# A change to a kernel

A Trainium2 kernel in Tile for eight cores. Each change is traced through the code before it is run; then its result is given, and at the end why.

## The inputs

From the reference program:

~~~python
D_MODEL = 1024
BATCH = 1
SEQ = 128
DEPTH = 2
DEC_BATCH = 1
DEC_SEQ = 256
PAST_LEN = 128
GRID_W = 64
N_MIXERS = 2
N_CONV_LAYERS = (DEPTH + 1) // 2
N_DN_LAYERS = DEPTH // 2
D_FF = 2816
CONV_WIDTH = 31
DN_HEADS = 8
DN_DK = 128
DN_DV = 128
DN_QK = DN_HEADS * DN_DK
DN_VD = DN_HEADS * DN_DV
DN_PROJ = 2 * DN_QK + 2 * DN_VD + 4 * DN_HEADS
DN_SHORT_CONV = 3
DN_CHUNK = 64
N_MOD = 9
DEEPNORM_ALPHA = (2.0 * DEPTH) ** 0.25
DEEPNORM_BETA = (8.0 * DEPTH) ** -0.25
LN_EPS = 1e-5
kernel_name = "hybrid_conv_deltanet_flow_step"
_drawn_inputs = setup_float32
def setup_float32(seed: int = 0) -> dict:
    key = jax.random.key(0)
    ks = jax.random.split(key, 32)
    f32 = jnp.float32
    nrm = lambda i, shape, s: jax.random.normal(ks[i], shape, f32) * s
    d = D_MODEL
    dt = jnp.exp(jax.random.uniform(ks[24], (N_DN_LAYERS, 2, DN_HEADS), f32, np.log(1e-3), np.log(1e-1)))
    return {
        "x_prompt": nrm(0, (BATCH, SEQ, d), 1.0),
        "x_sample": nrm(1, (DEC_BATCH, DEC_SEQ, d), 1.0),
        "state_delta": nrm(2, (DEC_BATCH, N_DN_LAYERS, 2, DN_HEADS, DN_DK, DN_DV), 0.3),
        "c": nrm(3, (DEC_BATCH, d), 1.0),
        "c_ctx": nrm(4, (d,), 1.0),
        "w_mod": nrm(5, (DEPTH, d, N_MOD * d), 0.5 * d ** -0.5),
        "b_mod": nrm(6, (DEPTH, N_MOD * d), 0.02),
        "ln_g": 1.0 + nrm(7, (DEPTH, 3, d), 0.02),
        "ln_b": nrm(8, (DEPTH, 3, d), 0.02),
        "ffn_w_in": nrm(9, (DEPTH, 2, d, 2 * D_FF), d ** -0.5),
        "ffn_w_out": nrm(10, (DEPTH, 2, D_FF, d), DEEPNORM_BETA * D_FF ** -0.5),
        "cv_w1": nrm(11, (N_CONV_LAYERS, d, 2 * d), d ** -0.5),
        "cv_b1": nrm(12, (N_CONV_LAYERS, 2 * d), 0.02),
        "cv_dw": nrm(13, (N_CONV_LAYERS, CONV_WIDTH, d), CONV_WIDTH ** -0.5),
        "cv_dwb": nrm(14, (N_CONV_LAYERS, d), 0.02),
        "cv_ln_g": 1.0 + nrm(15, (N_CONV_LAYERS, d), 0.02),
        "cv_ln_b": nrm(16, (N_CONV_LAYERS, d), 0.02),
        "cv_w2": nrm(17, (N_CONV_LAYERS, d, d), DEEPNORM_BETA * d ** -0.5),
        "cv_b2": nrm(18, (N_CONV_LAYERS, d), 0.02),
        "dn_w_in": nrm(19, (N_DN_LAYERS, d, DN_PROJ), d ** -0.5),
        "dn_conv": nrm(20, (N_DN_LAYERS, DN_SHORT_CONV, 2 * DN_QK + DN_VD), DN_SHORT_CONV ** -0.5),
        "dn_a_log": jnp.log(jax.random.uniform(ks[21], (N_DN_LAYERS, 2, DN_HEADS), f32, 1.0, 16.0)),
        "dn_dt_bias": jnp.log(jnp.expm1(dt)),
        "dn_norm_g": 1.0 + nrm(22, (N_DN_LAYERS, DN_DV), 0.02),
        "dn_w_out": nrm(23, (N_DN_LAYERS, DN_VD, d), DEEPNORM_BETA * DN_VD ** -0.5),
    }
def setup_float32(seed=0):
    import zlib
    import numpy as np
    out = dict(_drawn_inputs(seed))
    spreads = {}
    factors = {'cv_b1': 8.0,
     'cv_dwb': 8.0,
     'cv_ln_g': 31.196,
     'cv_ln_b': 30.938,
     'cv_b2': 8.0,
     'dn_norm_g': 58.929}
    for name, (base, spread) in spreads.items():
        noise = np.random.default_rng([zlib.crc32(name.encode()), seed]).standard_normal(out[name].shape)
        drawn = base * np.exp(spread * noise) if base else spread * noise
        out[name] = __import__('jax').numpy.asarray(drawn.astype(out[name].dtype))
    for name, factor in factors.items():
        out[name] = (out[name] * factor).astype(out[name].dtype)
    return out
def setup_inputs():
    return {k: jnp.asarray(v).astype(jnp.bfloat16) for k, v in setup_float32(0).items()}
~~~

## The kernel

This version passes the check below. Parts that the changes do not touch are left out, as marked.

~~~python
import concourse.bass as bass
import concourse.tile as tile
from concourse import mybir
BF = mybir.dt.bfloat16
F32 = mybir.dt.float32
I32 = mybir.dt.int32
AF = mybir.ActivationFunctionType
ALU = mybir.AluOpType
A8 = ("core_a", "core_b", "hbm")
GROUPS = [list(range(8))]
ALPHA = 4.0 ** 0.25
EPS = 1e-5
KT = [(0, 128), (128, 128), (256, 96)]
def input_shard_spec():
    return {
        "x_prompt": (None, A8, None),
        "state_delta": (None, None, None, A8, None, None),
        "ffn_w_out": (None, None, A8, None),
        "cv_dw": (None, None, A8),
        "cv_dwb": (None, A8),
        "cv_w2": (None, A8, None),
        "dn_w_out": (None, A8, None),
    }
def kernel(tc, ins, outs):
# ... lines 25 to 30 left out
    with es:
        cp = es.enter_context(tc.tile_pool(name="const", bufs=1))
        wp = es.enter_context(tc.tile_pool(name="wts", bufs=1))
        ap = es.enter_context(tc.tile_pool(name="act", bufs=1))
        sp = es.enter_context(tc.tile_pool(name="small", bufs=4))
        wm_es = contextlib.ExitStack()
        wmp = wm_es.enter_context(tc.tile_pool(name="wm", bufs=1))
        ps_ff = es.enter_context(tc.tile_pool(name="psff", bufs=2, space=bass.MemoryType.PSUM))
        ps_wo = es.enter_context(tc.tile_pool(name="pswo", bufs=2, space=bass.MemoryType.PSUM))
        ps_rd = es.enter_context(tc.tile_pool(name="psrd", bufs=2, space=bass.MemoryType.PSUM))
        ps_dn = es.enter_context(tc.tile_pool(name="psdn", bufs=2, space=bass.MemoryType.PSUM))
        V, S, G, T = nc.vector, nc.scalar, nc.gpsimd, nc.tensor
        def tt(out, a, b, op, eng=None):
            return (eng or V).tensor_tensor(out=out, in0=a, in1=b, op=op)
        def mul(out, a, b, eng=None):
            return tt(out, a, b, ALU.mult, eng)
        def add(out, a, b, eng=None):
            return tt(out, a, b, ALU.add, eng)
        def ts(out, a, s1, op0, s2=None, op1=None, eng=None):
            kw = dict(out=out, in0=a, scalar1=s1, scalar2=s2, op0=op0)
            if op1 is not None:
                kw["op1"] = op1
            return (eng or V).tensor_scalar(**kw)
        def stt(out, a, s, b, op0, op1):
            return V.scalar_tensor_tensor(out=out, in0=a, scalar=s, in1=b, op0=op0, op1=op1)
        def rsqrt(v, n, tag):
            y = sp.tile([128, n], F32, name="rs_y" + tag, tag="rs_y" + tag, bufs=2)
            a = sp.tile([128, n], F32, name="rs_a" + tag, tag="rs_a" + tag)
            ts(y[:].bitcast(I32), v.bitcast(I32), -0.5, ALU.mult, 1597463007.0, ALU.add)
            for _ in range(2):
                mul(a[:], y[:], y[:])
                stt(a[:], a[:], -0.5, v, ALU.mult, ALU.mult)
                stt(y[:], a[:], 1.5, y[:], ALU.add, ALU.mult)
            return y
        def rsqrt_act(v, n, tag):
            y = sp.tile([128, n], F32, name="ra" + tag, tag="ra" + tag, bufs=2)
            tc.add_manual_dep(S.activation(y[:], v, AF.Ln).ins, loads[-1], NOSYNC, reason="table set")
            S.activation(y[:], y[:], AF.Exp, scale=-0.5)
            return y
        loads = []
        def load_tables(name):
            i = S.preload_act_table_set(name)
            tc.keep_in_program_order(i)
            loads.append(i.ins.name)
        LNEXP, TANH = "natural_log_exp_and_others", "exp_and_others"
        ln11 = []
        ones_f = cp.tile([128, 128], F32, name="ones_f")
        G.memset(ones_f[:], 1.0)
        idf = cp.tile([128, 128], F32, name="idf")
        G.affine_select(out=idf[:], in_=ones_f[:], pattern=[[-1, 128]], compare_op=ALU.is_equal, fill=0.0,
                        base=0, channel_multiplier=1)
        idb = cp.tile([128, 128], BF, name="idb")
        G.tensor_copy(out=idb[:], in_=idf[:])
        ones_b = cp.tile([128, 128], BF, name="ones_b")
        V.memset(ones_b[:], 1.0)
        r1024 = cp.tile([8, 1], F32, name="r1024")
        V.memset(r1024[:], 1.0 / 1024.0)
        warm = cp.tile([128, 1], F32, name="warm")
        onesd = cp.tile([128, 128], BF, name="onesd")
        V.memset(onesd[:], 1.0 / 1024.0)
        tri = cp.tile([128, 2, 128], F32, name="tri")
        negm = cp.tile([128, 2, 128], F32, name="negm")
        zero_f = cp.tile([128, 128], F32, name="zero_f")
# ... lines 94 to 98 left out
        blk = cp.tile([128, 128], BF, name="blk")
        t8 = cp.tile([128, 8, 16], F32, name="t8")
# ... lines 101 to 104 left out
        n2i = cp.tile([128, 128], BF, name="n2i")
        ts(n2i[:], idf[:], -2.0, ALU.mult)
        nid = cp.tile([128, 128], BF, name="nid")
        tt(nid[:], ones_b[:], idb[:], ALU.subtract)
        qks = cp.tile([128, 4], F32, name="qks")
# ... lines 110 to 112 left out
        def rows_tile(name, parts, eng=None):
            n = sum(p[1] for p in parts)
            rt = cp.tile([n, 128], BF, name=name)
            o = 0
            for src, k in parts:
                (eng or S.dma_start)(out=rt[o:o + k, :], in_=src)
                o += k
            return rt, n
        def rows_T(name, rt, n):
            ps = ps_dn.tile([128, 128], BF, name="psT", tag="dn")
            T.transpose(ps[:, 0:n], rt[:], idb[0:n, 0:n])
            ct = cp.tile([128, n], F32, name=name + "T")
            V.tensor_copy(out=ct[:], in_=ps[:, 0:n])
            return ct
        SYNC = mybir.DependencyInfo(mybir.DependencyClass.Sync, mybir.DependencyReason.DATA)
        NOSYNC = mybir.DependencyInfo(mybir.DependencyClass.NoSync, mybir.DependencyReason.DATA)
        wq = []
        depth = [8]
        def wdma(out, in_):
            i = nc.sync.dma_start(out=out, in_=in_)
            if len(wq) >= depth[0]:
                tc.add_manual_dep(i.ins, wq[-depth[0]].ins.name, SYNC, reason="weight queue depth")
            wq.append(i)
        def kp(ap2):
            return ap2.rearrange("(k p) n -> p k n", p=128)
# ... lines 138 to 141 left out
        xr = cp.tile([48, 1024], BF, name="xr")
        S.dma_start(out=xr[0:16, :], in_=ins["x_prompt"][0])
        S.activation(warm[:], ones_f[:, 0:1], AF.Silu)
        wmA = wmp.tile([128, 8, 256], BF, name="wmA")
# ... lines 146 to 150 left out
        def ln_rows(l):
            return rows_tile("rows_l%d" % l, [
                (ins["b_mod"][l].rearrange("(r p) -> r p", p=128), 72),
                (ins["ln_g"][l].rearrange("s (r p) -> (s r) p", p=128), 24),
                (ins["ln_b"][l].rearrange("s (r p) -> (s r) p", p=128), 24),
            ], wdma)
# ... lines 157 to 159 left out
        def load_ffn_in(l, j):
            w = wp.tile([128, 8, 2, 352], BF, name="wi%d%d" % (l, j), tag="wi", bufs=2)
            v = ins["ffn_w_in"][l, j].rearrange("(k p) (h n) -> k p h n", p=128, h=2)
            for k in range(8):
                wdma(w[:, k], v[k][:, :, ds(pid * 352, 352)])
                if held:
                    o, i = held.pop(0)
                    nc.sync.dma_start(out=o, in_=i)
            return w
        def load_ffn_out(l, j):
            w = wp.tile([128, 3, 1024], BF, name="wo%d%d" % (l, j), tag="wo", bufs=2)
            for k, (o, n) in enumerate(KT):
                wdma(w[0:n, k, :], ins["ffn_w_out"][l, j][o:o + n])
            return w
        w_in, w_out = {}, {}
        w_in[0, 0] = load_ffn_in(0, 0)
        wmB = wmp.tile([128, 8, 384], BF, name="wmB")
# ... lines 177 to 179 left out
        r2 = cp.tile([23, 128], BF, name="rows_2")
# ... lines 181 to 189 left out
        wmD = wmp.tile([128, 8, 512], BF, name="wmD")
# ... lines 191 to 199 left out
        cw1 = wp.tile([128, 8, 2, 128], BF, name="cw1")
# ... lines 201 to 204 left out
        cw2 = wp.tile([128, 1, 1024], BF, name="cw2")
        wdma(cw2[:, 0, :], ins["cv_w2"][0])
        w_in[0, 1] = load_ffn_in(0, 1)
        w_out[0, 1] = load_ffn_out(0, 1)
        lnrows.append(ln_rows(1))
        depth[0] = 2
        wmC = wmp.tile([128, 8, 1152], BF, name="wmC")
# ... lines 212 to 215 left out
        dwi = wp.tile([128, 8, 4, 128], BF, name="dwi")
# ... lines 217 to 220 left out
        selin = wp.tile([128, 36, 8], BF, name="selin")
# ... lines 222 to 224 left out
        s0 = wp.tile([128, 2, 128], BF, name="s0")
        wdma(s0[:], ins["state_delta"][0, 0].rearrange("d h k v -> k (d h) v"))
        dwo = wp.tile([128, 1, 1024], BF, name="dwo")
        wdma(dwo[:, 0, :], ins["dn_w_out"][0])
        w_in[1, 1] = load_ffn_in(1, 1)
        w_out[1, 1] = load_ffn_out(1, 1)
        def allgather(dst, src, stream, pat="R p f -> S p R f"):
            with tc.collective(replica_groups=GROUPS, shared_outs=[dst], sems=1, stream=stream) as cc:
                (r,) = cc.sems
                inc = cc.remote_dma_broadcast_einops(dst, src, remote_sem=r, repeat=pat)
                cc.wait_inc(r, inc, acquire=[dst])
        def alltoall(dst, src, stream):
            with tc.collective(replica_groups=GROUPS, shared_outs=[dst], sems=1, stream=stream) as cc:
                (r,) = cc.sems
                inc = cc.remote_dma_broadcast_einops(dst, src, remote_sem=r, rearrange="R p S f -> S p R f")
                cc.wait_inc(r, inc, acquire=[dst])
        events = {}
        clock = [0.0]
        def signal(name, lat=0.0):
            events[name] = clock[0] + lat
        def drive(procs):
            live = [[ready, prio, k, g, None] for k, (g, ready, prio) in enumerate(procs)]
            while live:
                best = None
                for p in live:
                    if p[4] is not None:
                        if p[4] not in events:
                            continue
                        p[0] = max(p[0], events[p[4]])
                        p[4] = None
                    key = (max(p[0], clock[0]), p[1], p[2])
                    if best is None or key < best[0]:
                        best = (key, p)
                p = best[1]
                start = max(p[0], clock[0])
                clock[0] = start
                try:
                    out = next(p[3])
                except StopIteration:
                    live.remove(p)
                    continue
                if isinstance(out, str):
                    p[4] = out
                    continue
                dur, lat, p[1] = out[:3]
                clock[0] = start + dur
                p[0] = clock[0] + lat
        ET = mybir.EngineType
        es.enter_context(tc.manual_schedule(engines={ET.PE}))
        condT = rows_T("cond", rc, nrc)
        sc = cp.tile([128, 8, 2], BF, name="sc")
        S.activation(sc[:].rearrange("p k c -> p c k"), condT[:].rearrange("p (c k) -> p c k", c=2), AF.Silu)
        M = [cp.tile([128, 72, 2], F32, name="M%d" % l) for l in range(2)]
        lnT = {}
        def mod_mm(mine, cols, blocks):
            n = len(blocks)
            ps = ps_rd.tile([128, 2 * n], F32, name="psm", tag="rd")
            for i, j in enumerate(blocks):
                for k in range(8):
                    T.matmul(ps[:, 2 * i:2 * i + 2], lhsT=cols(j, k), rhs=sc[:, k, :], start=k == 0, stop=k == 7)
            V.tensor_copy(out=mine[:, 2 * blocks[0]:2 * blocks[0] + 2 * n], in_=ps[:])
        def mod_tiles(name, nblk):
            return (cp.tile([128, 2 * nblk], F32, name=name + "_m"), cp.tile([128, 8, 2 * nblk], F32, name=name + "_e"))
        def mod_add(l, lo, nblk, ev):
            bT = lnT[l][:, lo:lo + 8 * nblk]
            tc.keep_in_program_order(
                add(M[l][:, lo:lo + 8 * nblk, :], ev[:].rearrange("p r (j c) -> p (r j) c", c=2),
                    bT.unsqueeze(2).broadcast_to([128, 8 * nblk, 2])))
        def mslot(l, s):
            return M[l][:, 8 * s:8 * s + 8, :]
# ... lines 295 to 297 left out
        psx = ps_dn.tile([128, 8, 48], BF, name="psx", tag="dn")
        for k in range(8):
            T.transpose(psx[:, k, :], xr[:, k * 128:(k + 1) * 128], idb[0:48, 0:48])
        xT = cp.tile([128, 8, 48], F32, name="xT")
# ... lines 302 to 304 left out
        sl1 = cp.tile([128, 8, 2], F32, name="sl1")
        ts(sl1[:], mslot(0, 1), 1.0, ALU.add)
        CH = [1, 2, 0]
        COND = [0, 1, 1]
        def bc(t, j):
            return t[:, :, COND[j]:COND[j] + 1].broadcast_to([128, 8, 16])
        def v3(t):
            return t[:].rearrange("p (k t) -> p k t", k=8)
        xa, hs, hg = {}, {}, {}
        def gather_h(j):
            hg[j] = ap.tile([128, 8, 128], BF, name="hg%d" % j, bufs=2)
            allgather(hg[j][:], hs[j][:], "c%d" % j)
        def hk(j, k):
            return hg[j][:, :, k * 16:(k + 1) * 16]
        for j in CH:
            hs[j] = ap.tile([128, 128], BF, name="hs%d" % j, bufs=2)
            tmp = sp.tile([128, 128], F32, name="h0t", tag="h0t")
# ... lines 322 to 324 left out
        for j in CH:
            xa[j] = ap.tile([128, 128], F32, name="xa%d" % j, bufs=2)
            V.tensor_scalar(out=v3(xa[j]), in0=xT[:, :, 16 * j:16 * j + 16], scalar1=ALPHA, scalar2=None, op0=ALU.mult)
        diag = wp.tile([128, 31, 128], BF, name="diag")
        dwT = rows_T("rows_dw", rdw, nrdw)
        for k in range(31):
            i = ts(diag[:, k, :], idb[:], dwT[:, k:k + 1], ALU.mult)
            tc.add_manual_dep(i.ins, last_h.ins.name, NOSYNC, reason="after the first gathers")
        GA, C = {}, {}
        SQ, EV = {}, []
        R2 = {}
        def gate_const(l, s):
            g = cp.tile([128, 8, 2], F32, name="gate%d%d" % (l, s))
            f = 1.0 if s == 1 else (0.5 if l == 0 else 0.25)
            ts(g[:], mslot(l, 3 * s + 2), f, ALU.mult)
            GA[l, s] = g
        def ln_const(l, s):
# ... lines 342 to 345 left out
            if (l, s) == (1, 2):
                C[l, s] = (None, None, gx, bx)
                return
            nl, ns = (l, s + 1) if s < 2 else (l + 1, 0)
            g1 = cp.tile([128, 8, 2], F32, name="g1_%d%d" % (l, s))
            b1 = cp.tile([128, 8, 2], F32, name="b1_%d%d" % (l, s))
            ga = cp.tile([128, 8, 2], F32, name="ga_%d%d" % (l, s))
            ba = cp.tile([128, 8, 2], F32, name="ba_%d%d" % (l, s))
# ... lines 354 to 360 left out
        P_R = 0.0
        def pf(j):
            return 1.0 + 0.1 * CH.index(j)
        def residual_ln(j, yr, l, s):
            ps = ps_rd.tile([128, 128], F32, name="psrd", tag="rd")
            for r in range(8):
                T.matmul(ps[:], lhsT=idb[:], rhs=yr[:, r, :], start=r == 0, stop=r == 7 and (l, s) != (0, 1))
            if (l, s) == (0, 1):
                T.matmul(ps[:], lhsT=idb[:], rhs=R2["b2x"][:].rearrange("p k t -> p (k t)"), start=False, stop=True)
            r = ap.tile([128, 128], F32, name="r%d" % j)
            mul(v3(r), ps[:].rearrange("p (k t) -> p k t", k=8), bc(GA[l, s], j))
            add(r[:], r[:], xa[j][:])
            rs = ap.tile([128, 2, 128], BF, name="rs%d" % j)
            SQ[j] = S.activation(rs[:, 1, :], r[:], AF.Square)
            V.tensor_copy(out=rs[:, 0, :], in_=r[:])
            if (l, s) == (1, 2) and j == 0:
                keep_warm(7)
            if (l, s) == (1, 1):
                keep_warm(12 if j == 0 else 4, ps_dn, "dn")
            yield 0.5, 1.3, P_R, 0.6
            g1, b1, ga, ba = C[l, s]
            st = ps_rd.tile([128, 2, 16], F32, name="st", tag="rd")
            for k in range(8):
                T.matmul(st[:], lhsT=onesd[:], rhs=rs[:, :, k * 16:(k + 1) * 16], start=k == 0, stop=k == 7)
            if (l, s) == (1, 2) and j != 1:
                keep_warm(16)
            if (l, s) == (1, 1):
                keep_warm(7, ps_dn, "dn")
            m2 = sp.tile([128, 16], F32, name="m2", tag="m2")
            S.activation(m2[:], st[:, 0, :], AF.Square)
            xm = ap.tile([128, 128], F32, name="xm%d" % j)
            tt(v3(xm), v3(r), st[:, 0:1, :].broadcast_to([128, 8, 16]), ALU.subtract)
            v = sp.tile([128, 16], F32, name="var", tag="var")
            tt(v[:], st[:, 1, :], m2[:], ALU.subtract)
            ts(v[:], v[:], 0.0, ALU.max, EPS, ALU.add)
            x1 = ap.tile([128, 128], F32, name="x1%d" % j)
            x2 = ap.tile([128, 128], F32, name="x2%d" % j)
            by_act = (l, s) == (1, 1) or ((l, s) == (1, 2) and j != CH[0])
            y = (rsqrt_act if by_act else rsqrt)(v[:], 16, "l%d" % j)
            mul(v3(x1), v3(xm), bc(ga if g1 is None else g1, j))
            if (l, s) == (1, 1):
                ln11.append(j)
                if len(ln11) == 3:
                    load_tables(TANH)
            yb = y[:].unsqueeze(1).broadcast_to([128, 8, 16])
            mul(v3(x1), v3(x1), yb)
            if g1 is None:
                xo = ap.tile([128, 128], BF, name="xo%d" % j)
                add(v3(xo), v3(x1), bc(ba, j))
                hs[j] = xo
                yield 0.4, 3.4, P_R, 1.9
                return
            hs[j] = ap.tile([128, 128], BF, name="hs%d" % j, bufs=2)
            add(v3(hs[j]), v3(x1), bc(b1, j))
            yield 0.4, 2.8, P_R
            gather_h(j)
            mul(v3(x2), v3(xm), bc(ga, j), eng=G)
            mul(v3(x2), v3(x2), yb, eng=G)
            xa[j] = ap.tile([128, 128], F32, name="xa%d" % j, bufs=2)
            add(v3(xa[j]), v3(x2), bc(ba, j), eng=G)
            yield 0.0, 2.0, pf(j)
        def out_half(yp, parts, q):
            po = ps_wo.tile([128, 4, 128], F32, name="pswo", tag="wo")
            for b in range(4):
                blk = 4 * q + b
                for m, (w, a) in enumerate(parts):
                    T.matmul(po[:, b, :], lhsT=w[:, blk * 128:(blk + 1) * 128], rhs=a,
                             start=m == 0, stop=m == len(parts) - 1)
            dst = yp[:, :, 4 * q:4 * q + 4, :].rearrange("p s b t -> p b s t")
            src = po[:].rearrange("p b (s t) -> p b s t", s=8)
            EV.append(S.activation(dst, src, AF.Copy))
        YR = {}
        glu_mul = []
        def out_proj(j, parts):
            yp = ap.tile([128, 8, 8, 16], BF, name="yp%d" % j)
            d = 4 * len(parts) * 0.062
            out_half(yp, parts, 0)
            yield d, 0.0, P_R + 0.1
            out_half(yp, parts, 1)
            yr = ap.tile([128, 8, 128], BF, name="yr%d" % j)
            alltoall(yr[:], yp[:].rearrange("p s b t -> p s (b t)"), "c%d" % j)
            YR[j] = yr
            yield d, 2.8, P_R
        def ffn(j, l, jj):
            wi, wo = w_in[l, jj], w_out[l, jj]
            act = ap.tile([128, 3, 128], BF, name="act%d" % j)
            if (l, jj) == (0, 0) and j == CH[0]:
                acc = {}
                for m in range(3):
                    for h in range(2):
                        pool, tag = ((ps_ff, "ff"), (ps_wo, "wo"), (ps_dn, "dn"))[m]
                        acc[m, h] = pool.tile([128, 128], F32, name="psf%d%d" % (m, h), tag=tag)
                for k in range(8):
                    for m, (o, n) in enumerate(KT):
                        for h in range(2):
                            T.matmul(acc[m, h][0:n, :], lhsT=wi[:, k, h, o:o + n], rhs=hk(j, k), start=k == 0, stop=k == 7)
                for m, (o, n) in enumerate(KT):
                    sg = sp.tile([128, 128], F32, name="sg", tag="sg")
                    S.activation(sg[0:n, :], acc[m, 1][0:n, :], AF.Silu)
                    mul(act[0:n, m, :], acc[m, 0][0:n, :], sg[0:n, :])
                yield 4.5, 1.2, pf(j)
            for m, (o, n) in enumerate(KT if not ((l, jj) == (0, 0) and j == CH[0]) else []):
                ps = ps_ff.tile([128, 2, 128], F32, name="psff", tag="ff")
# ... lines 464 to 466 left out
                sg = sp.tile([128, 128], F32, name="sg", tag="sg")
                if l == 0:
                    S.activation(sg[0:n, :], ps[0:n, 1, :], AF.Silu)
                else:
                    S.activation(sg[0:n, :], ps[0:n, 1, :], AF.Tanh, scale=0.5)
                    if jj == 1 and j == CH[2] and m == 2:
                        load_tables(LNEXP)
                    i = stt(sg[0:n, :], sg[0:n, :], 1.0, ps[0:n, 1, :], ALU.add, ALU.mult)
                    tc.add_manual_dep(i.ins, glu_mul[-1].ins.name, NOSYNC, reason="frees its bank first")
                glu_mul.append(mul(act[0:n, m, :], ps[0:n, 0, :], sg[0:n, :]))
                yield 1.1, 0.9 if m == 2 else 0.0, pf(j), 0.2 if l == 0 else 0.45
            yield from out_proj(j, [(wo[0:n, m, :], act[0:n, m, :]) for m, (o, n) in enumerate(KT)])
        cdiag = wp.tile([128, 9, 128], BF, name="cdiag")
        msk = cp.tile([128, 2, 8], F32, name="msk")
# ... lines 481 to 483 left out
        mh = cp.tile([128, 2], F32, name="mh")
        V.tensor_copy(out=mh[:].unsqueeze(2), in_=msk[:, :, ds(pidv, 1)])
        pad_p = cp.tile([128, 158], BF, name="pad_p")
        pad_h = cp.tile([128, 4, 94], BF, name="pad_h")
        pad_v = cp.tile([128, 10, 64], BF, name="pad_v")
        for t in (pad_p, pad_h, pad_v):
            V.memset(t[:], 0.0)
        def keep_warm(n, pool=None, tag="rd"):
            ps = (pool or ps_rd).tile([128, 128], F32, name="pswarm", tag=tag)
            for _ in range(n):
                T.matmul(ps[:], lhsT=idb[:], rhs=idb[:], start=True, stop=True)
        def conv_in(j):
            ps = ps_ff.tile([128, 2, 128], F32, name="psff", tag="ff")
# ... lines 497 to 499 left out
            sg = sp.tile([128, 128], F32, name="sg", tag="sg")
# ... lines 501 to 505 left out
            else:
                a = sp.tile([128, 128], BF, name="aglu", tag="aglu")
# ... lines 508 to 511 left out
        CS = {}
        def conv_taps(js, srcs):
            for j, src in zip(js, srcs):
                y = ap.tile([128, 128], F32, name="cy%d" % j)
                ys = ap.tile([128, 2, 128], BF, name="cys%d" % j)
                S.activation(ys[:, 1, :], src, AF.Square, bias=R2["dwb"])
                ts(ys[:, 0, :], src, R2["dwb"], ALU.add)
                CS[j] = (y, ys)
            for j, src in zip(js, srcs):
                S.activation(CS[j][0][:], src, AF.Identity, bias=R2["dwb"])
        def conv_stats(j):
            y, ys = CS[j]
            pq = ps_rd.tile([1, 256], F32, name="pq", tag="rd")
            T.matmul(pq[:], lhsT=ones_b[:, 0:1], rhs=ys[:].rearrange("p a t -> p (a t)"), start=True, stop=True)
            q1 = ap.tile([1, 256], F32, name="cq%d" % j)
            V.tensor_copy(out=q1[:], in_=pq[:])
            q8 = ap.tile([8, 256], F32, name="cq8%d" % j)
            allgather(q8[:], q1[:], "c%d" % j, "R p f -> S (R p) f")
            CS[j] = (y, q8)
        def conv_tail(j):
            y, q8 = CS[j]
            pc = ps_rd.tile([128, 2], F32, name="pcs", tag="rd")
            for i in range(2):
                T.matmul(pc[:, i:i + 1], lhsT=q8[:, 128 * i:128 * i + 128], rhs=r1024[:, 0:1], start=True, stop=True)
            m = sp.tile([128, 2], F32, name="cm", tag="cm")
            V.tensor_copy(out=m[:], in_=pc[:])
            v = sp.tile([128, 1], F32, name="cvar", tag="cvar")
            mul(v[:], m[:, 0:1], m[:, 0:1])
            tt(v[:], m[:, 1:2], v[:], ALU.subtract)
            ts(v[:], v[:], 0.0, ALU.max, EPS, ALU.add)
            rs = rsqrt(v[:], 1, "c")
            nm = sp.tile([128, 1], F32, name="cnm", tag="cnm")
            mul(nm[:], m[:, 0:1], rs[:])
            yield 0.1, 3.0, P_R, 1.0
            pb = ps_rd.tile([128, 2, 128], F32, name="pcb", tag="rd")
            T.matmul(pb[:, 0, :], lhsT=rs[:].broadcast_to([128, 128]), rhs=idf[:], start=True, stop=True)
            T.matmul(pb[:, 1, :], lhsT=nm[:].broadcast_to([128, 128]), rhs=idf[:], start=True, stop=True)
            t = sp.tile([128, 128], F32, name="h0t", tag="h0t")
            mul(t[:], y[:], pb[:, 0, :])
            tt(t[:], t[:], pb[:, 1, :], ALU.subtract)
            a = ap.tile([128, 128], BF, name="ca%d" % j)
            S.activation(a[:], t[:], AF.Silu, bias=R2["cb"], scale=R2["cg"])
            yield 0.4, 1.4, P_R, 0.4
            yield from out_proj(j, [(cw2[:, 0, :], a[:])])
        def conv(j):
# ... lines 557 to 559 left out
            if j == 0:
                yield 1.0, 1.2, pf(j)
                psc = ps_dn.tile([128, 128], F32, name="psc", tag="dn")
                for k in range(31):
                    T.matmul(psc[:], lhsT=diag[:, k, :], rhs=pad_p[:, k:k + 128], start=k == 0, stop=k == 30)
                    if k % 8 == 7:
                        yield 0.6, 0.0, P_R + 0.2
                conv_taps([0], [psc[:]])
                yield 0.5, 0.8, P_R
            elif j == 1:
                signal("cin", 2.0)
                yield 1.0, 0.0, P_R
                yield "taps"
            else:
                yield "cin"
                yield 1.0, 1.4, pf(j)
                psc = ps_dn.tile([128, 256], F32, name="psc2", tag="dn")
                keep_warm(10)
                taps = [(diag[:, k, :], pad_h[:, :, k:k + 64]) for k in range(31)]
                taps += [(diag[:, 12 + i, :], pad_v[:, i:i + 4, :]) for i in range(7)]
                for i, (w, x) in enumerate(taps):
                    T.matmul(psc[:], lhsT=w, rhs=x, start=i == 0, stop=i == 37)
                    if i % 8 == 7:
                        yield 1.1, 0.0, P_R + 0.1
                conv_taps([1, 2], [psc[:, 0:128], psc[:, 128:256]])
                signal("taps", 2.0)
                yield 0.8, 1.3, P_R + 0.1
            conv_stats(j)
            yield 0.2, 2.6, P_R
            yield from conv_tail(j)
        D = {}
        def dn_setup():
            dp = es.enter_context(tc.tile_pool(name="dnp", bufs=1, reuse_waits="tile"))
            D["p"] = dp
            sel = dp.tile([128, 36], BF, name="sel")
            tc.keep_in_program_order(V.tensor_copy(out=sel[:].unsqueeze(2), in_=selin[:, :, ds(pidv, 1)]))
            D["sel"] = sel
            nega = dp.tile([128, 2], F32, name="nega")
            S.activation(nega[:], sel[:, 32:34], AF.Exp)
            ts(nega[:], nega[:], -1.0, ALU.mult)
            dtb = dp.tile([128, 2], F32, name="dtb")
            V.tensor_copy(out=dtb[:], in_=sel[:, 34:36])
            D["nega"], D["dtb"] = nega, dtb
            D["qkvp"] = [dp.tile([128, 3, 130], BF, name="qkvp0"), dp.tile([128, 3, 258], BF, name="qkvp1")]
            for t in D["qkvp"]:
                V.memset(t[:], 0.0)
            D["zs"] = [dp.tile([128, 128], BF, name="zs0"), dp.tile([128, 256], BF, name="zs1")]
            D["la"] = dp.tile([128, 3, 2], F32, name="la")
            D["y"] = dp.tile([128, 3, 2], F32, name="ygate")
            D["beta"] = dp.tile([128, 3, 2], F32, name="beta")
            hng = dp.tile([128, 1], F32, name="hng")
# ... lines 611 to 614 left out
        def dn_proj(j):
# ... lines 616 to 618 left out
            pgt = ps_rd.tile([4, 128], F32, name="psgt", tag="rd")
            for k in range(8):
                T.matmul(pgt[:], lhsT=D["sel"][:, 4 * k:4 * k + 4], rhs=hk(j, k), start=k == 0, stop=k == 7)
            gt = dp.tile([4, 128], F32, name="gt%d" % j)
            V.tensor_copy(out=gt[:], in_=pgt[:])
            qkvp = D["qkvp"][st]
            def part(q):
                ps = ps_ff.tile([128, 128], F32, name="psp%d" % q, tag="ff")
                for k in range(8):
                    T.matmul(ps[:], lhsT=dwi[:, k, q, :], rhs=hk(j, k), start=k == 0, stop=k == 7)
                if q < 3:
                    S.activation(qkvp[:, q, 1 + 128 * c:129 + 128 * c], ps[:], AF.Copy)
                return ps
# ... lines 632 to 637 left out
            pg = ps_rd.tile([128, 4], F32, name="psg", tag="rd")
# ... lines 639 to 646 left out
            zt = sp.tile([128, 128], F32, name="zt", tag="sg")
# ... lines 648 to 650 left out
        OG, FIN = {}, {}
        def dn_stream(st, chunks):
# ... lines 653 to 655 left out
            L = 128 * nC
# ... lines 657 to 664 left out
            m = sp.tile(gs, F32, name="mgate", tag="mgate")
            ab = sp.tile(gs, F32, name="abgate", tag="abgate")
            tg = sp.tile(gs, F32, name="tgate", tag="tgate")
            w = sp.tile(gs, F32, name="wgate", tag="wgate")
            e = sp.tile(gs, F32, name="egate", tag="egate")
# ... lines 670 to 679 left out
            psqk = ps_ff.tile([128, 2, L], F32, name="psqk", tag="ff")
# ... lines 681 to 683 left out
            psv = ps_wo.tile([128, L], F32, name="psv", tag="wo")
            for k in range(3):
                T.matmul(psv[:], lhsT=cdiag[:, 6 + k, :], rhs=qkvp[:, 2, k:k + L], start=k == 0, stop=k == 2)
            qk = dp.tile([128, 2, L], F32, name="qk" + n)
            S.activation(qk[:], psqk[:], AF.Tanh, scale=0.5)
            stt(qk[:], qk[:], 1.0, psqk[:], ALU.add, ALU.mult)
            sq = dp.tile([128, 2, L], BF, name="sq" + n)
            S.activation(sq[:], qk[:], AF.Square)
            vt = dp.tile([128, L], F32, name="vt" + n)
            vT = dp.tile([128, L], BF, name="vT" + n)
# ... lines 694 to 698 left out
            pss = ps_rd.tile([128, 2 * nC], F32, name="pss", tag="rd")
# ... lines 700 to 703 left out
            ss = sp.tile([128, 2 * nC], F32, name="ss", tag="ss")
# ... lines 705 to 708 left out
            E = dp.tile([128, 2, 2, 128], F32, name="E" + n, tag="E", bufs=1)
            Ei = dp.tile([128, nC, 2, 128], BF, name="Ei" + n)
            Es = dp.tile([128, nC, 2, 128], BF, name="Es" + n)
            egB = dp.tile([128, nC, 2, 128], BF, name="egB" + n)
            cols = dp.tile([128, nC, 6], F32, name="cols" + n)
            for ci, j in enumerate(chunks):
                pg = ps_dn.tile([128, 2, 130], F32, name="pgB", tag="dn")
# ... lines 716 to 728 left out
            ecol = dp.tile([128, nC, 6], F32, name="ecol" + n)
            S.activation(ecol[:], cols[:], AF.Exp)
            neg = dp.tile([128, nC, 2], F32, name="neg" + n)
            ts(neg[:], ecol[:, :, 0:2], -1.0, ALU.mult)
            yield 0.6 * nC, (1.0 if nC == 1 else 0.2), pr, 0.9 * nC
            qkn = dp.tile([128, 2, L], BF, name="qkn" + n)
            ktok = dp.tile([128, nC, 128], BF, name="ktok" + n)
            vtok = dp.tile([128, nC, 128], BF, name="vtok" + n)
            psb = ps_ff.tile([128, 2, L], F32, name="psb", tag="ff")
# ... lines 738 to 743 left out
            PT = dp.tile([128, nC, 2, 128], BF, name="PT" + n)
            X = dp.tile([128, nC, 2, 128], BF, name="X" + n)
            qg = dp.tile([128, nC, 2, 128], BF, name="qg" + n)
            kd = dp.tile([128, nC, 2, 128], BF, name="kd" + n)
            pks = []
            for ci, j in enumerate(chunks):
                kT = qkn[:, 1, 128 * ci:128 * ci + 128]
                pk = ps_ff.tile([128, 2, 128], F32, name="pk", tag="ff")
# ... lines 752 to 755 left out
            def bcP(t):
                return t[:].unsqueeze(1).broadcast_to([128, nP, 128])
            Xf = X[:].rearrange("p c d f -> p (c d) f")
            XD = dp.tile([128, nP, 128], BF, name="XD" + n)
            Vv = dp.tile([128, nP, 128], BF, name="V0" + n)
# ... lines 761 to 764 left out
            pst = ps_dn.tile([128, nC, 2, 128], BF, name="pst", tag="dn")
# ... lines 766 to 773 left out
            pt = ps_dn.tile([128, nP, 128], BF, name="ptA", tag="dn")
            for p in range(nP):
                T.transpose(pt[:, p, :], XD[:, p, :], idb[:])
            ADT = dp.tile([128, nP, 128], BF, name="ADT" + n)
            add(ADT[:], pt[:], bcP(idb))
            A = dp.tile([128, nP, 128], BF, name="A" + n)
            add(A[:], Xf, bcP(idb), eng=G)
            yield 0.062 * nP, 0.5 * X1, pr
            VT = None
            U = dp.tile([128, nC, 2, 128], BF, name="U" + n)
# ... lines 784 to 787 left out
            for it in range(6):
                if st == 1:
                    keep_warm(3)
                pa = ps_dn.tile([128, nP, 128], F32, name="pa", tag="dn")
# ... lines 792 to 797 left out
                IE = dp.tile([128, nP, 128], BF, name="IE" + n, bufs=2)
# ... lines 799 to 811 left out
                pb = ps_ff.tile([128, nP, 128], F32, name="pb", tag="ff")
# ... lines 813 to 815 left out
                if 2 <= it < 5:
                    pc = ps_wo.tile([128, nP, 128], F32, name="pc", tag="wo")
                    for p in range(nP):
                        T.matmul(pc[:, p, :], lhsT=Vv[:, p, :], rhs=IE[:, p, :], start=True, stop=True)
                    VT = dp.tile([128, nP, 128], BF, name="VT" + n, bufs=2)
                    ts(VT[:], pc[:], -1.0, ALU.mult)
                    pd *= 2
                Vv = dp.tile([128, nP, 128], BF, name="Vn" + n, bufs=2)
# ... lines 824 to 828 left out
                if st == 1 and it == 2:
                    for d in range(2):
                        ci = 0 if d == 0 else nC - 1
                        p1 = ps_rd.tile([128, 128], F32, name="p1", tag="rd")
                        T.matmul(p1[:], lhsT=qkn[:, 1, 128 * ci:128 * ci + 128], rhs=St[d, 0], start=True, stop=True)
                        rr[d] = dp.tile([128, 128], BF, name="r%d%s" % (d, n), bufs=2)
                        stt(rr[d][:], p1[:], neg[:, ci, d:d + 1], vtok[:, ci, :], ALU.mult, ALU.add)
                yield pd, 0.9, pr, 0.3 * nC
            fin = dp.tile([128, 2, 128], BF, name="fin" + n)
            for step in range(nC):
                cis = [step, nC - 1 - step]
                if st == 1 and step > 0:
                    for d in range(2):
                        ci = cis[d]
                        p1 = ps_rd.tile([128, 128], F32, name="p1", tag="rd")
                        T.matmul(p1[:], lhsT=qkn[:, 1, 128 * ci:128 * ci + 128], rhs=St[d, step], start=True, stop=True)
                        rr[d] = dp.tile([128, 128], BF, name="r%d%s" % (d, n), bufs=2)
                        stt(rr[d][:], p1[:], neg[:, ci, d:d + 1], vtok[:, ci, :], ALU.mult, ALU.add)
                    yield 0.12, 0.7, pr
                for d in range(2):
                    ci = cis[d]
                    p2 = ps_dn.tile([128, 128], F32, name="p2", tag="dn")
# ... lines 851 to 857 left out
                if st == 1 and step + 1 < nC:
                    for d in range(2):
                        ci = cis[d]
                        p3 = ps_dn.tile([128, 128], F32, name="p3", tag="dn")
                        T.matmul(p3[:], lhsT=kd[:, ci, d, :], rhs=U[:, ci, d, :], start=True, stop=True)
                        sn = dp.tile([128, 128], BF, name="sn%d" % d)
# ... lines 864 to 866 left out
            po = (ps_wo if st == 1 else ps_rd).tile([128, nC, 128], F32, name="po", tag="wo" if st == 1 else "rd")
# ... lines 868 to 877 left out
            osq = dp.tile([128, nC, 128], BF, name="osq" + n)
            so = sp.tile([128, nC], F32, name="so", tag="so")
            for ci in range(nC):
                S.activation(osq[:, ci, :], po[:, ci, :], AF.Square, accum_out=so[:, ci:ci + 1])
            ts(so[:], so[:], 1.0 / 128.0, ALU.mult, EPS, ALU.add)
            on = rsqrt_act(so[:], nC, "o%d" % st)
            otok = dp.tile([128, nC, 128], BF, name="otok" + n)
            for ci in range(nC):
                if ci == 0:
                    S.activation(otok[:, ci, :], po[:, ci, :], AF.Copy, scale=on[:, ci:ci + 1])
                else:
                    ts(otok[:, ci, :], po[:, ci, :], on[:, ci:ci + 1], ALU.mult)
            if st == 0:
                for d in range(2):
                    p3 = ps_dn.tile([128, 128], F32, name="p3", tag="dn")
# ... lines 893 to 896 left out
            pot = ps_dn.tile([128, nC, 128], BF, name="pot", tag="dn")
            for ci in range(nC):
                T.transpose(pot[:, ci, :], otok[:, ci, :], idb[:])
            og = dp.tile([128, nC, 128], BF, name="og" + n)
            stt(og[:].rearrange("p c f -> p (c f)"), pot[:].rearrange("p c f -> p (c f)"), D["hng"][:], D["zs"][st][:],
                ALU.mult, ALU.mult)
            for ci, j in enumerate(chunks):
                OG[j] = og[:, ci, :]
            if st == 1:
                signal("og", 1.2)
            yield 0.12 * nC, 0.8, pr
        def modulation():
            mBm, mBe = mod_tiles("mB", 3)
            mod_mm(mBm, lambda j, k: wmB[:, k, j * 128:(j + 1) * 128], [0, 1, 2])
            allgather(mBe[:], mBm[:], "m")
            yield 0.7, 2.6, 0.0
            mod_add(0, 16, 3, mBe)
            gate_const(0, 0)
            ln_const(0, 0)
            signal("c00", 1.0)
            yield 0.0, 6.0, 0.0
            mDm, mDe = mod_tiles("mD", 4)
            mod_mm(mDm, lambda j, k: wmD[:, k, j * 128:(j + 1) * 128], [0, 1, 2, 3])
            allgather(mDe[:], mDm[:], "m")
            r2T = rows_T("rows_2", r2, nr2)
            R2.update(cg=r2T[:, 0:1], cb=r2T[:, 1:2], b2=r2T[:, 2:10], b1=r2T[:, 10:12], dwb=r2T[:, 12:13],
                      ng=r2T[:, 13:14], dn=r2T[:, 14:23])
            hb = cp.tile([128, 1], F32, name="hb")
            ts(hb[:], r2T[:, 11:12], 0.5, ALU.mult)
            R2["hb"] = hb
            b2x = cp.tile([128, 8, 16], BF, name="b2x")
            V.tensor_copy(out=b2x[:], in_=R2["b2"].unsqueeze(2).broadcast_to([128, 8, 16]))
            R2["b2x"] = b2x
            yield 0.9, 2.6, 0.0
            mod_add(0, 40, 4, mDe)
            gate_const(0, 1)
            gate_const(0, 2)
            ln_const(0, 1)
            signal("c01")
            yield 0.0, 22.0, 3.0
            mCm, mCe = mod_tiles("mC", 9)
            lnT[1] = rows_T("rows_l1", *lnrows[1])
            for h in range(3):
                mod_mm(mCm, lambda j, k: wmC[:, k, j * 128:(j + 1) * 128], [3 * h, 3 * h + 1, 3 * h + 2])
                yield 0.9, 0.5, 3.0
            allgather(mCe[:], mCm[:], "m")
            yield 0.0, 3.0, 0.0
            mod_add(1, 0, 9, mCe)
            for s in range(3):
                gate_const(1, s)
            ln_const(0, 2)
            signal("c02")
            yield 0.0, 8.0, 0.0
            ln_const(1, 0)
            yield 0.0, 8.0, 0.0
            ln_const(1, 1)
            yield 0.0, 8.0, 0.0
            ln_const(1, 2)
            signal("c12")
            yield 0.0, 0.0, 9.0
        def state_out():
            yield "state"
            fin = FIN[0]
            fing = D["p"].tile([128, 8, 256], BF, name="fing")
            allgather(fing[:], fin[:].rearrange("p d v -> p (d v)"), "m")
            for d in range(2):
                nc.sync.dma_start(out=outs[2][0, 0].rearrange("d h k v -> k h d v")[:, :, d, :],
                                  in_=fing[:, :, 128 * d:128 * d + 128])
            yield 0.0, 0.0, 9.0
        def chain(j):
            yield from ffn(j, 0, 0)
            yield "c00"
            yield from residual_ln(j, YR[j], 0, 0)
            yield "c01"
            yield from conv(j)
            yield from residual_ln(j, YR[j], 0, 1)
            yield from ffn(j, 0, 1)
            yield "c02"
            yield from residual_ln(j, YR[j], 0, 2)
            yield from ffn(j, 1, 0)
            if j == CH[0]:
                yield "c12"
                wm_es.close()
                dn_setup()
                signal("dn")
            yield "dn"
            yield from residual_ln(j, YR[j], 1, 0)
            yield from dn_proj(j)
            if j == 0:
                yield "snewt"
                yield from dn_stream(0, [0])
                signal("state", 8.0)
            elif j == 1:
                yield "og"
            else:
                yield "pa"
                yield from dn_stream(1, [1, 2])
            yield from out_proj(j, [(dwo[:, 0, :], OG[j])])
            yield from residual_ln(j, YR[j], 1, 1)
            yield from ffn(j, 1, 1)
            yield from residual_ln(j, YR[j], 1, 2)
            xs = ap.tile([16, 1024], BF, name="xs%d" % j)
            for h in range(2):
                pt = ps_dn.tile([16, 512], BF, name="pf%d" % h, tag="dn")
                for k in range(4):
                    T.transpose(pt[:, k * 128:(k + 1) * 128], hs[j][:, (4 * h + k) * 16:(4 * h + k + 1) * 16], idb[:])
                if h == 0:
                    S.activation(xs[:, 0:512], pt[:], AF.Copy)
                else:
                    V.tensor_copy(out=xs[:, 512:1024], in_=pt[:])
            xg = ap.tile([128, 1024], BF, name="xg%d" % j)
            allgather(xg[:], xs[:], "c%d" % j, "R p f -> S (R p) f")
            dst = outs[0][0] if j == 0 else outs[1][0][128 * (j - 1):128 * j]
            nc.sync.dma_start(out=dst, in_=xg[:])
            yield 0.6, 0.0, 9.0
        drive([(chain(1), 2.2, pf(1)), (chain(2), 2.9, pf(2)), (chain(0), 3.6, pf(0)), (modulation(), 7.0, 0.0),
               (state_out(), 0.0, 9.0)])
        for i in EV[-2:]:
            tc.add_manual_dep(SQ[2].ins, i.ins.name, NOSYNC, reason="ready first")
~~~

## The check

Each version is built for the chip and then run in the instruction-level simulator with its race detector on. The run must end, and the outputs must be finite and agree with the reference within bounds. A version can fail by a data race, a semaphore race, a deadlock, NaN or inf, wrong values, a read of memory that it has not written, or a refusal by the build. The simulator fills memory that was never written with NaN and refuses most reads of bytes that still belong to an earlier tile. Tile gives a tile its slot at its first write; tiles of one tag take their slots in the order in which the code first writes them, while other ready work may be reordered; a deadlock over slots is found when the kernel is built. The race detector takes semaphore waits and drains, with what follows from them, as order. Queue order serves between TensorE's matmuls and transposes, except in the row-tile case below; on another engine it does not order a compute instruction's write after an earlier compute instruction's read, whatever the distance. It also counts as data races, when nothing orders them, two engines on one PSUM bank and 32-partition quadrant, reads included; two matmuls from different row tiles of one tiling mode into one bank and quadrant; and two Pool instructions in which different Q7 cores both read or both write the same 16 partitions, the cores being counted from each operand's start partition. A wait on an engine's compute instruction covers its earlier compute instructions. Most reads of SBUF or PSUM bytes last written under another tensor's name are refused, padding included.

## Change 1, to the kernel above

~~~diff
--- before.py
+++ after.py
@@ -331,7 +331,7 @@
             i = ts(diag[:, k, :], idb[:], dwT[:, k:k + 1], ALU.mult)
             tc.add_manual_dep(i.ins, last_h.ins.name, NOSYNC, reason="after the first gathers")
         GA, C = {}, {}
-        SQ, EV = {}, []
+        EV = []
         R2 = {}
         def gate_const(l, s):
             g = cp.tile([128, 8, 2], F32, name="gate%d%d" % (l, s))
@@ -371,13 +371,17 @@
             mul(v3(r), ps[:].rearrange("p (k t) -> p k t", k=8), bc(GA[l, s], j))
             add(r[:], r[:], xa[j][:])
             rs = ap.tile([128, 2, 128], BF, name="rs%d" % j)
-            SQ[j] = S.activation(rs[:, 1, :], r[:], AF.Square)
+            sq = S.activation(rs[:, 1, :], r[:], AF.Square)
+            nev = len(EV)
             V.tensor_copy(out=rs[:, 0, :], in_=r[:])
             if (l, s) == (1, 2) and j == 0:
                 keep_warm(7)
             if (l, s) == (1, 1):
                 keep_warm(12 if j == 0 else 4, ps_dn, "dn")
             yield 0.5, 1.3, P_R, 0.6
+            if (l, s) == (1, 2):
+                for i in EV[nev:]:
+                    tc.add_manual_dep(sq.ins, i.ins.name, NOSYNC, reason="ready first")
             g1, b1, ga, ba = C[l, s]
             st = ps_rd.tile([128, 2, 16], F32, name="st", tag="rd")
             for k in range(8):
@@ -419,24 +423,32 @@
             xa[j] = ap.tile([128, 128], F32, name="xa%d" % j, bufs=2)
             add(v3(xa[j]), v3(x2), bc(ba, j), eng=G)
             yield 0.0, 2.0, pf(j)
-        def out_half(yp, parts, q):
-            po = ps_wo.tile([128, 4, 128], F32, name="pswo", tag="wo")
-            for b in range(4):
-                blk = 4 * q + b
-                for m, (w, a) in enumerate(parts):
+        def out_mm(po, parts, q, ms):
+            for m in ms:
+                w, a = parts[m]
+                for b in range(4):
+                    blk = 4 * q + b
                     T.matmul(po[:, b, :], lhsT=w[:, blk * 128:(blk + 1) * 128], rhs=a,
-                             start=m == 0, stop=m == len(parts) - 1)
+                             start=m == 0 and b == 0, stop=m == len(parts) - 1 and b == 3)
+        def out_evict(po, yp, q):
             dst = yp[:, :, 4 * q:4 * q + 4, :].rearrange("p s b t -> p b s t")
-            src = po[:].rearrange("p b (s t) -> p b s t", s=8)
-            EV.append(S.activation(dst, src, AF.Copy))
+            EV.append(S.activation(dst, po[:].rearrange("p b (s t) -> p b s t", s=8), AF.Copy))
         YR = {}
         glu_mul = []
         def out_proj(j, parts):
             yp = ap.tile([128, 8, 8, 16], BF, name="yp%d" % j)
-            d = 4 * len(parts) * 0.062
-            out_half(yp, parts, 0)
-            yield d, 0.0, P_R + 0.1
-            out_half(yp, parts, 1)
+            M_ = len(parts)
+            po = [ps_wo.tile([128, 4, 128], F32, name="pswo", tag="wo") for q in range(2)]
+            if M_ > 1:
+                for q in range(2):
+                    out_mm(po[q], parts, q, range(M_ - 1))
+                yield 8 * (M_ - 1) * 0.062, 0.0, P_R + 0.1
+            for q in range(2):
+                out_mm(po[q], parts, q, [M_ - 1])
+                out_evict(po[q], yp, q)
+                if q == 0:
+                    yield 0.25, 0.0, P_R + 0.1
+            d = 0.25
             yr = ap.tile([128, 8, 128], BF, name="yr%d" % j)
             alltoall(yr[:], yp[:].rearrange("p s b t -> p s (b t)"), "c%d" % j)
             YR[j] = yr
@@ -474,7 +486,7 @@
                     i = stt(sg[0:n, :], sg[0:n, :], 1.0, ps[0:n, 1, :], ALU.add, ALU.mult)
                     tc.add_manual_dep(i.ins, glu_mul[-1].ins.name, NOSYNC, reason="frees its bank first")
                 glu_mul.append(mul(act[0:n, m, :], ps[0:n, 0, :], sg[0:n, :]))
-                yield 1.1, 0.9 if m == 2 else 0.0, pf(j), 0.2 if l == 0 else 0.45
+                yield 1.1, 0.0, pf(j)
             yield from out_proj(j, [(wo[0:n, m, :], act[0:n, m, :]) for m, (o, n) in enumerate(KT)])
         cdiag = wp.tile([128, 9, 128], BF, name="cdiag")
         msk = cp.tile([128, 2, 8], F32, name="msk")
@@ -1011,5 +1023,3 @@
             yield 0.6, 0.0, 9.0
         drive([(chain(1), 2.2, pf(1)), (chain(2), 2.9, pf(2)), (chain(0), 3.6, pf(0)), (modulation(), 7.0, 0.0),
                (state_out(), 0.0, 9.0)])
-        for i in EV[-2:]:
-            tc.add_manual_dep(SQ[2].ins, i.ins.name, NOSYNC, reason="ready first")
~~~

### Trace

1. Hunks in order.
 - `SQ, EV = {}, []` becomes `EV = []`.
 - `residual_ln`: `sq` is local, `nev = len(EV)`, and after the first yield at (1,2) a NOSYNC edge runs from `sq` to each eviction appended meanwhile.
 - `out_half` splits into `out_mm` and `out_evict`. The loops become m outer, b inner, with one start and one stop per bank.
 - `out_proj` makes two tiles of tag "wo" (2 slots of one bank). With more than one part, both are filled up to the last part before a yield.
 - `ffn`: the yield after m == 2 loses its 0.9 latency.
 - The closing loop over `EV[-2:]` goes, and with it the last use of `SQ`.

2. Names. The printed uses of `SQ` are the assignment and the closing loop; both go. `sq` in `residual_ln` is local, and `sq` in `dn_stream` is a different function's. `blk` inside `out_mm` is local, as it was in `out_half`. `d = 0.25` is bound before the final `yield d, 2.8, P_R`.

3. Accumulation flags. Does one start per bank leave three column blocks without a fresh start? `po` is [128,4,128] F32: 4*128*4 = 2048 bytes, one full bank. For three parts, m=0,b=0 has start=True and writes columns 0..127. The Trainium skill on PSUM says that such a matmul clears the bits of the whole 2 KiB bank on every quadrant written; M=128 covers all four. Then m=0 with b=1, 2, 3 and start=False finds clear bits and overwrites, setting them. At m=1 all four blocks add, and at m=2 (K=96) they add again. No later start touches that bank within the group. For one part, `ms` is [0]: b=0 starts, b=1..3 overwrite. This is the listed idiom of one `first_mm` for groups on disjoint columns. The stop flag falls only on the last b; that page gives `last_mm` no observable effect. Values are the same sums in the same m order.

4. Operands. `w[:, blk * 128:...]` with `a` is unchanged: blocks 0..3 for q=0, 4..7 for q=1. The first stage of an ffn uses `act` parts 0 and 1 (128 rows each), the last stage `act[0:96, 2, :]`. All three are written by `mul(act[0:n, m, :], ...)`, traced before `out_proj` starts, so dropping the 0.9 latency removes only a modelled delay in `drive`; Tile's semaphores carry the real dependence. Row tiles all start at partition 0.

5. Eviction against writing. `out_evict(po[0])` is a ScalarE read of one bank while TensorE goes on to `po[1]`, another bank. The eviction follows the last matmul into its tile by data dependence, and each slot's next writer waits for its release.

6. Slots. Could two "wo" tiles held across a yield lock up the in-order PE queue? `tc.manual_schedule(engines={ET.PE})` fixes TensorE order as code order. After the first stage of a three-part projection both slots are held and neither eviction is traced. A matmul into a further "wo" tile placed at that yield would wait for evictions whose matmuls come later on PE: a cycle. So the question is who can run there.

7. The yield is `8 * (M_ - 1) * 0.062` = 0.992, latency 0, priority 0.1. `drive` compares (max(ready, clock), priority, index). The holder is ready at the clock itself, so only a process already ready and with priority below 0.1, or 0.1 with a lower index, goes first.
 - Another ffn enters `out_proj` at pf(j), 1.0 to 1.2, and loses.
 - `residual_ln` and `modulation` at 0.0 may enter, but take only "rd" and "dn" banks.
 - The remaining "wo" users are a one-part projection after `conv_tail` (entered at P_R), the projections after the delta stage, and, in `dn_stream`, `psv` (in its first step, before any yield at `pr`) and `pc` and `po`, at `pr`, whose definition is left out.

8. First trips. Chain 1 at (0,0) puts acc for m=1 in both "wo" slots. Their Silu and mul are traced before the next yield, so the releases do not depend on later PE work. Its projection then runs to its evictions unless a 0.0 step intervenes; at that time these are modulation or residual steps.

9. Middle trip, conv. All three chains wait for "c01" before `conv`, and chain 1 also waits for "taps". From a conv projection to the held state in ffn(0,1) the modelled path is about 0.5+2.8 for the projection, 0.5+1.3+0.4+2.8 for the norm, 2.0 for the gather and 3.3 for ffn, then 0.99: over 13. The tap work of both streams together is about 8, so a chain is unlikely to leave conv that much later than another.

10. Last trip, delta stage. Chain 0 starts `dn_stream(0)` only at "snewt", whose signal is in unprinted lines. Chains 1 and 2 then need a projection, a norm, a gather and three ffn steps, about 15, before holding both slots. Chain 0's `pc` in iterations 2..4, and its one-part projection, would have to become ready inside one 0.99 stage at a priority below 0.1. Printed lines neither place them there nor exclude it, so this stays open as a possibility, not a finding. Where a one-part projection itself yields, it has evicted `po[0]` already and has not written `po[1]`, so it holds nothing without a traced release.

11. New edges. Can `sq` waiting on later-traced evictions close a cycle? What depends on `sq` is the `st` matmul, traced after the resume. The evictions depend on matmuls traced during the yield, hence earlier on PE than `st`. The removed loop also pointed an earlier Square at later evictions. Could the kept-in-order LNEXP load sit between `sq` and such an eviction? The yield leaves 1.3 of latency. A load step of 1.1 then the first stage of 0.99 uses it up, and the resumed norm at 0.0 beats the 0.1 of the step that evicts. The load and a following eviction of that chain therefore do not both fall in the window.

12. Forecast. The values follow from the bit rule, and bank use is disjoint. The riskiest new access is the first write of `po[1]` while `po[0]` is unfinished. It is closed for other ffns by pf(j) above `P_R + 0.1`; the conv users are kept off by timing only. If anything fails it should be a slot deadlock at build; passing is the likelier forecast.

Verdict before the run: it passes the check (chance of passing: 74 in 100).

### Result

The version passed the check.

## Why change 1 passed

A near version deadlocked:

~~~text
concourse.bass_interp.DeadlockException: Deadlock detected!
Core 0, ins I-3944, InstActivation from kernel.py::374 deadlocked waiting for instruction I-4030, InstActivation from kernel.py::430 to start in instruction I-3944
Core 0, ins I-3944, InstActivation from kernel.py::374 deadlocked waiting for instruction I-4035, InstActivation from kernel.py::430 to start in instruction I-3944
Core 0, ins I-3985, InstMatmult from kernel.py::384 deadlocked waiting for instruction I-3944, InstActivation from kernel.py::374 to complete in instruction I-3985
[cut]
~~~

From that version to this one:

~~~diff
--- before.py
+++ after.py
@@ -332,5 +332,5 @@
             tc.add_manual_dep(i.ins, last_h.ins.name, NOSYNC, reason="after the first gathers")
         GA, C = {}, {}
-        SQ, EV = {}, []
+        EV = []
         R2 = {}
         def gate_const(l, s):
@@ -372,5 +372,6 @@
             add(r[:], r[:], xa[j][:])
             rs = ap.tile([128, 2, 128], BF, name="rs%d" % j)
-            SQ[j] = S.activation(rs[:, 1, :], r[:], AF.Square)
+            sq = S.activation(rs[:, 1, :], r[:], AF.Square)
+            nev = len(EV)
             V.tensor_copy(out=rs[:, 0, :], in_=r[:])
             if (l, s) == (1, 2) and j == 0:
@@ -379,4 +380,7 @@
                 keep_warm(12 if j == 0 else 4, ps_dn, "dn")
             yield 0.5, 1.3, P_R, 0.6
+            if (l, s) == (1, 2):
+                for i in EV[nev:]:
+                    tc.add_manual_dep(sq.ins, i.ins.name, NOSYNC, reason="ready first")
             g1, b1, ga, ba = C[l, s]
             st = ps_rd.tile([128, 2, 16], F32, name="st", tag="rd")
@@ -425,5 +429,6 @@
                 for b in range(4):
                     blk = 4 * q + b
-                    T.matmul(po[:, b, :], lhsT=w[:, blk * 128:(blk + 1) * 128], rhs=a, start=m == 0, stop=m == len(parts) - 1)
+                    T.matmul(po[:, b, :], lhsT=w[:, blk * 128:(blk + 1) * 128], rhs=a,
+                             start=m == 0 and b == 0, stop=m == len(parts) - 1 and b == 3)
         def out_evict(po, yp, q):
             dst = yp[:, :, 4 * q:4 * q + 4, :].rearrange("p s b t -> p b s t")
@@ -1019,4 +1024,2 @@
         drive([(chain(1), 2.2, pf(1)), (chain(2), 2.9, pf(2)), (chain(0), 3.6, pf(0)), (modulation(), 7.0, 0.0),
                (state_out(), 0.0, 9.0)])
-        for i in EV[-2:]:
-            tc.add_manual_dep(SQ[2].ins, i.ins.name, NOSYNC, reason="ready first")
~~~

The version holds because each order edge now points from a Square only to evictions traced before the statistics matmul that needs it. `nev = len(EV)` is taken right after the Square. After `yield 0.5, 1.3, P_R, 0.6` the loop over `EV[nev:]` adds edges, and only then is `T.matmul(st[:], lhsT=onesd[:]` traced. TensorE keeps program order here (`manual_schedule(engines={ET.PE})`), so every matmul feeding those evictions precedes `st`.

The near version kept the loop over `EV[-2:]` with `SQ[2]`, which takes the last two evictions of the whole trace. Its message gives two links of the ring: Square I-3944 waits for evictions I-4030 and I-4035 to start, and matmul I-3985 waits for Square I-3944. Likely the matmuls of those evictions stand behind I-3985 on TensorE; the message is cut before that link. In the kernel before the change, which passed, the same loop was safe by the interleaving `drive` gave; the near version has new steps in `out_proj` and no 0.9 latency in `ffn`, and which of these moved it is not shown. The rule comes from the code and the message.

The near version also had `start=m == 0` for every b with m outer. By the Trainium skill's PSUM page, each such start clears the bank's bits, so in three-part projections blocks 0 to 2 would lose part 0 (not run: the deadlock came first). `start=m == 0 and b == 0` prevents that.

On a chip. No chip run of this version is shown, and a pass in the simulator leaves that open.

The trace in hindsight. Step 11 decided the real risk: edges reach only evictions whose matmuls precede `st`, which is what the near version lacked. Step 3 closed the other one, the flags, correctly: 4*128*4 = 2048 bytes, one start per bank. The numbers recount: 8*2*0.062 = 0.992; taps 3*0.6 + 0.5 + 4*1.1 + 0.8 = 7.5, "about 8"; the path in step 9 is 13.6 up to the held state.

Step 12 ranked a slot cycle as the riskiest place, while the near version broke at the edges of step 11. Steps 7 and 10 rest on left-out lines (`pr`, "snewt"); the result settles that no slot deadlock arises in this schedule.

To carry over. When a change splits work that a hand-driven TensorE order interleaves, recheck every manual edge chosen by position in a list: the target's matmuls must be traced before the matmul that waits for the edge's holder. When an accumulation loop is turned so that several column groups of one PSUM bank are open at once on the same quadrants, only the first matmul there may start.
